# Transformer layer with sink and forget-gate attention and a squared-ReLU MLP

A Trainium2 kernel in Tile, and a series of changes to it. Each change is traced through the code, then its result is given.

The kernel projects the input on the tensor engine with each float32 operand split into a high and a low F32R part, then runs eight windowed sink heads (`heads_a`) and eight forget-gated heads (`heads_b`). Scores reach PSUM, the vector engine adds the bias and takes the row minimum of the negated scores, the scalar engine exponentiates, `mix_a` and `mix_b` store unnormalised results in `mix_d`, except that `p` 3 is normalised in `scores_b` and stays in SBUF, and `inverse_to` stores reciprocal denominators in `rd_d`. Queued fillers interleave the `project_b` projections and the first half of the output product with the attention units, paced by the length of `marks`. The MLP uses a seven-product block scheme in `up` and `down`, with intermediates in `hid_d` and single-buffered slots (`m0` to `m4`, `w0` to `w6`, `r0`, `r1`, `c0` to `c13`). Generated semaphores order accesses to each tile, and a tile that reuses a slot waits for every access of the tile before it.

## The inputs

The reference program's inputs, by name, type and shape:

~~~text
x: float32 [1, 1024, 1024]
attn_norm_g: float32 [1024]
w_in: float32 [1024, 2312]
b_forget: float32 [8]
q_norm_a: float32 [64]
k_norm_a: float32 [64]
sink_logits: float32 [8]
q_norm_b: float32 [64]
k_norm_b: float32 [64]
w_out: float32 [1024, 1024]
mlp_norm_g: float32 [1024]
w_up: float32 [1024, 4096]
w_down: float32 [4096, 1024]
~~~

## The kernel

This version passes the check below.

~~~python
import math
from contextlib import ExitStack, nullcontext
import concourse.bass as bass
import concourse.tile as tile
from concourse import mybir
from concourse._compat import with_exitstack
F32 = mybir.dt.float32
F32R = mybir.dt.float32r
BF16 = mybir.dt.bfloat16
AF = mybir.ActivationFunctionType
ALU = mybir.AluOpType
AX = mybir.AxisListType
PSUM = bass.MemoryType.PSUM
P = 128
D = 1024
S = 1024
KT = D // P
NT = S // P
HD = 64
NH = 8
FF = 4096
NF = FF // P
NJ = NF // 2
EPS = 1e-6
WN = 392
NW = 7
NWARM = 8
HPO = 8000
HPA = 5000
NU = 4
NS = 4
DEPTH = 2
ORDER_B = (0, 2, 1, 3)
ORDER_END = (1, 3, 0, 2)
PACE = (
    0, 0, 0, 0, 0, 0, 8, 10,
    9, 10, 11, 12, 13, 14, 15, 16,
    19, 20, 21, 22, 23, 24, 25, 26,
    27, 28, 29, 30, 31, 32, 33, 34,
    36, 38, 39, 41, 42, 43, 45, 46,
)
BIG = 1e30
@with_exitstack
def hybrid_layer(
    ctx: ExitStack,
    tc: tile.TileContext,
    xT: bass.AP,
    x: bass.AP,
    vecs: bass.AP,
    w_a0: bass.AP,
    w_a1: bass.AP,
    w_b: bass.AP,
    w_o: bass.AP,
    w_u: bass.AP,
    w_d: bass.AP,
    yT: bass.AP,
):
    nc = tc.nc
    def mm(out, lhsT, rhs, start, stop):
        return nc.tensor.matmul(out, lhsT, rhs, start=start, stop=stop)
    def split(hi, lo, src, hi_eng, lo_eng):
        if hi_eng is nc.scalar:
            hi_eng.copy(hi, src)
        else:
            hi_eng.tensor_copy(hi, src)
        lo_eng.tensor_tensor(out=lo, in0=src, in1=hi.bitcast(F32), op=ALU.subtract)
    def rsqrt(pool, out, t, shape, tag):
        r0 = pool.tile(shape, F32, tag=tag + "r0", name="r0")
        u = pool.tile(shape, F32, tag=tag + "u", name="u")
        nc.scalar.activation(r0, t, AF.Ln)
        nc.scalar.activation(r0, r0, AF.Exp, scale=-0.5)
        nc.vector.tensor_tensor(out=u, in0=r0, in1=r0, op=ALU.mult)
        nc.vector.tensor_tensor(out=u, in0=u, in1=t, op=ALU.mult)
        nc.vector.tensor_scalar(
            out=u, in0=u, scalar1=-0.5, scalar2=1.5, op0=ALU.mult, op1=ALU.add
        )
        nc.vector.tensor_tensor(out=out, in0=r0, in1=u, op=ALU.mult)
    cp = ctx.enter_context(tc.tile_pool(name="cp", bufs=1))
    ident = cp.tile([P, P], F32, name="ident")
    nc.gpsimd.memset(ident, 0.0)
    nc.gpsimd.affine_select(
        out=ident, in_=ident, pattern=[[-1, P]], compare_op=ALU.not_equal,
        fill=1.0, base=0, channel_multiplier=1,
    )
    ident_b = cp.tile([P, P], BF16, name="ident_b")
    nc.vector.tensor_copy(ident_b, ident)
    ones1 = cp.tile([P, 1], F32, name="ones1")
    nc.vector.memset(ones1, 1.0)
    vt = cp.tile([P, 36], F32, name="vt")
    nc.scalar.dma_start(vt, vecs)
    nc.scalar.preload_act_table_set("natural_log_exp_and_others")
    ga, gm, vec, bfb, snk = (
        vt[:, a:b] for a, b in ((0, 8), (8, 16), (16, 20), (20, 28), (28, 36))
    )
    nsnk = cp.tile([P, NH], F32, name="nsnk")
    nc.vector.tensor_scalar_mul(nsnk, snk, -1.0)
    gqk = cp.tile([P, 2], F32, name="gqk")
    for i in range(2):
        nc.vector.tensor_tensor(
            out=gqk[:, i : i + 1], in0=vec[:, 2 * i : 2 * i + 1],
            in1=vec[:, 2 * i + 1 : 2 * i + 2], op=ALU.mult,
        )
    nc.vector.tensor_scalar_mul(gqk, gqk, -0.25 / math.sqrt(HD))
    rstd = cp.tile([P, NT], F32, name="rstd")
    ep2 = cp.tile([P, NT], F32, name="ep2")
    rqk = cp.tile([P, NT, 6], F32, name="rqk")
    mix_d = tc.dram_tile([KT, P, S], F32, name="mix_d")
    part_d = tc.dram_tile([KT, P, S], F32, name="part_d")
    h_d = tc.dram_tile([KT, P, S], F32, name="h_d")
    hid_d = tc.dram_tile([7, NJ, P, 512], F32, name="hid_d")
    c_d = tc.dram_tile([NH, S], F32, name="c_d")
    rd_d = tc.dram_tile([2 * NH, S], F32, name="rd_d")
    nm_a, dn_a = (cp.tile([P, NH, NT], F32, name=name) for name in ("nm_a", "dn_a"))
    dn_b = [cp.tile([P, 2, NT], F32, name=f"dn_b{i}") for i in range(2)]
    st_in = ExitStack()
    xg_p = st_in.enter_context(tc.tile_pool(name="xg_p", bufs=1, side="left"))
    xh = xg_p.tile([P, KT, S], F32R, name="xh")
    xl = xg_p.tile([P, KT, S], F32R, name="xl")
    wp = st_in.enter_context(tc.tile_pool(name="wp", bufs=1, side="left"))
    at = ExitStack()
    ap1 = at.enter_context(tc.tile_pool(name="ap1", bufs=1, side="right"))
    ap2 = at.enter_context(tc.tile_pool(name="ap2", bufs=1, side="right"))
    maskd = ap2.tile([P, P], F32, tag="mt", name="maskd", bufs=2)
    nc.gpsimd.memset(maskd, 0.0)
    nc.gpsimd.affine_select(
        out=maskd, in_=maskd, pattern=[[-1, P]], compare_op=ALU.is_ge,
        fill=BIG, base=0, channel_multiplier=1,
    )
    mask_b = cp.tile([P, P], BF16, name="mask_b")
    nc.vector.tensor_copy(mask_b, maskd)
    qk_t = lambda name: ap1.tile([P, NT, 384], F32, tag="qk", name=name, bufs=2)
    def w_tiles():
        return [
            wp.tile([P, WN], dt, tag=tag, name=tag, bufs=n)
            for tag, dt, n in (("wr", F32, 3), ("wh", F32R, 8), ("wl", F32R, 8))
        ]
    st0 = ExitStack()
    ps0 = st0.enter_context(tc.tile_pool(name="ps0", bufs=1, space=PSUM))
    qps = [ps0.tile([P, 512], F32, name=f"qps{t}") for t in range(NT)]
    warm = ap2.tile([P, 512], BF16, tag="u", name="warm", bufs=NU)
    nc.vector.memset(warm, 0.0)
    for _ in range(NWARM):
        mm(qps[7], warm[:, :P], warm, True, True)
    halves = [slice(c * 512, (c + 1) * 512) for c in range(2)]
    for k in range(KT):
        xr = ap2.tile([P, S], F32, tag="s", name="xr", bufs=NS)
        wr, wh, wl = w_tiles()
        nc.sync.dma_start(xr[:, halves[0]], xT[k * P : (k + 1) * P, halves[0]])
        nc.sync.dma_start(wr[:, :384], w_a0[:, k, :])
        nc.sync.dma_start(xr[:, halves[1]], xT[k * P : (k + 1) * P, halves[1]])
        split(wh[:, :384], wl[:, :384], wr[:, :384], nc.vector, nc.gpsimd if k else nc.vector)
        for cs in halves:
            nc.scalar.activation(xh[:, k, cs], xr[:, cs], AF.Copy, scale=ga[:, k : k + 1])
            nc.vector.scalar_tensor_tensor(
                out=xl[:, k, cs], in0=xr[:, cs], scalar=ga[:, k : k + 1],
                in1=xh[:, k, cs].bitcast(F32), op0=ALU.mult, op1=ALU.subtract,
            )
        passes = ((xh, wh), (xh, wl), (xl, wh))
        order = (
            [(t, j) for j in range(3) for t in range(NT)] if k == 0
            else [(t, j) for t in range(NT) for j in range(3)]
        )
        for t, j in order:
            x_, w_ = passes[j]
            mm(
                qps[t][:, :384], x_[:, k, t * P : (t + 1) * P], w_[:, :384],
                k == 0 and j == 0, k == KT - 1 and j == 2,
            )
    q0 = qk_t("q0")
    for t in range(NT):
        eng = (nc.vector.tensor_copy, nc.scalar.copy)[t % 2]
        eng(q0[:, t, :], qps[t][:, :384])
    st0.close()
    psa = ExitStack()
    pa = psa.enter_context(tc.tile_pool(name="pa", bufs=1, space=PSUM, reuse_waits="tile"))
    psd = ExitStack()
    pd = psd.enter_context(tc.tile_pool(name="pd", bufs=2, space=PSUM, reuse_waits="tile"))
    def load_w(src, n):
        his, los = [], []
        for k in range(KT):
            wr, wh, wl = w_tiles()
            nc.sync.dma_start(wr[:, :n], src[:, k, :])
            with tc.high_priority(offset=HPO):
                split(wh[:, :n], wl[:, :n], wr[:, :n], nc.scalar, nc.gpsimd)
            his.append(wh)
            los.append(wl)
        return his, los
    def proj(w, n, t):
        his, los = w
        ps = pd.tile([P, 512], F32, tag="pd", name="ps")
        tsl = slice(t * P, (t + 1) * P)
        for k in range(KT):
            mm(ps[:, :n], xh[:, k, tsl], his[k][:, :n], k == 0, False)
            mm(ps[:, :n], xh[:, k, tsl], los[k][:, :n], False, False)
            mm(ps[:, :n], xl[:, k, tsl], his[k][:, :n], False, k == KT - 1)
        return ps
    def qknorm(x, nh, tlo, thi, r=None):
        n = thi - tlo
        w = nh * HD
        sq = ap2.tile([P, 1024], F32, tag="sq", name="sq", bufs=1)
        sqv = sq[:, : n * w].rearrange("p (t c) -> p t c", t=n)
        xv = x[:, tlo:thi, :w]
        nc.gpsimd.tensor_tensor(out=sqv, in0=xv, in1=xv, op=ALU.mult)
        ss, r0, u = (
            ap2.tile([P, 16], F32, tag=tag, name=tag, bufs=2)[:, : n * nh]
            for tag in ("ss", "sr0", "su")
        )
        nc.vector.tensor_reduce(
            out=ss, in_=sq[:, : n * w].rearrange("p (g d) -> p g d", d=HD),
            axis=AX.X, op=ALU.add,
        )
        th = lambda a: a.rearrange("p (t h) -> p t h", h=nh)
        nc.vector.scalar_tensor_tensor(
            out=th(ss), in0=th(ss), scalar=1.0 / HD,
            in1=ep2[:, tlo:thi].unsqueeze(2).to_broadcast([P, n, nh]),
            op0=ALU.mult, op1=ALU.add,
        )
        nc.scalar.activation(r0, ss, AF.Ln)
        nc.scalar.activation(r0, r0, AF.Exp, scale=-0.5)
        nc.vector.tensor_tensor(out=u, in0=r0, in1=r0, op=ALU.mult)
        nc.vector.tensor_tensor(out=u, in0=u, in1=ss, op=ALU.mult)
        na = nh + (2 if r is not None else 0)
        if r is None:
            rv = ap2.tile([P, 16], F32, tag="r", name="r", bufs=2)[:, : n * nh]
            rv = th(rv)
        else:
            rv = r[:, tlo:thi, :]
        nc.vector.scalar_tensor_tensor(
            out=rv[:, :, :nh], in0=th(u), scalar=3.0, in1=th(r0),
            op0=ALU.subtract, op1=ALU.mult,
        )
        for t in range(n):
            xt = x[:, tlo + t, : na * HD].rearrange("p (h d) -> p h d", d=HD)
            nc.gpsimd.tensor_tensor(
                out=xt, in0=xt, in1=rv[:, t].unsqueeze(2).to_broadcast([P, na, HD]), op=ALU.mult
            )
    def split_v(src, name):
        v = ap1.tile([P, NT, P], F32R, tag="v", name=name, bufs=2)
        nc.vector.tensor_copy(v[:, :, :HD], src)
        nc.gpsimd.tensor_tensor(
            out=v[:, :, HD:], in0=src, in1=v[:, :, :HD].bitcast(F32), op=ALU.subtract
        )
        return v
    def q_split(hi, lo, src, gain):
        nc.scalar.activation(hi, src, AF.Copy, scale=gain)
        nc.vector.scalar_tensor_tensor(
            out=lo, in0=src, scalar=gain, in1=hi.bitcast(F32), op0=ALU.mult, op1=ALU.subtract
        )
    def turn(x, col, w, c, name):
        pt = pa.tile([P, 512], F32, tag="tr", name=name, bufs=2)
        for j in range(4):
            nc.tensor.transpose(
                pt[:w, j * P : (j + 1) * P], x[:, 4 * c + j, col : col + w], ident
            )
        return pt
    qa = {}
    rows_of = [slice(h * HD, (h + 1) * HD) for h in range(2)]
    def tiles_q_a(g, c):
        for j in range(2):
            qa[g, j, c] = ap2.tile([P, 2, 512], F32R, tag="q1", name=f"q1a{g}{j}", bufs=4)
    def make_q_a(g, c, j):
        x, col = (((q0, 0), (q3, 0)), ((q3, P), (q3, 2 * P)))[g][j]
        q1 = qa[g, j, c]
        pt = turn(x, col, P, c, "ptq")
        for h in range(2):
            r, ro = rows_of[h], rows_of[1 - h]
            q_split(q1[r, h, :], q1[ro, h, :], pt[r, :], gqk[r, 0:1])
    def make_q_b(x, p):
        q1 = [ap2.tile([P, S], F32R, tag="q1", name=f"q1b{p}{h}", bufs=4) for h in range(2)]
        for c in range(2):
            cs = slice(c * 512, (c + 1) * 512)
            pt = turn(x, 0, P, c, "ptq")
            for h in range(2):
                r, ro = rows_of[h], rows_of[1 - h]
                q_split(q1[h][r, cs], q1[h][ro, cs], pt[r, :], gqk[r, 1:2])
        return q1
    k2_of = [ap2.tile([P, S], F32R, name=f"k2z{i}") for i in range(2)]
    def k_split(k1, i, src, cs, both):
        r, ro = rows_of[i], rows_of[1 - i]
        nc.scalar.copy(k1[r, cs], src)
        nc.scalar.copy(k1[ro, cs], src)
        for rr in (r, ro) if both else (r,):
            nc.vector.tensor_tensor(
                out=k2_of[i][rr, cs], in0=src, in1=k1[r, cs].bitcast(F32), op=ALU.subtract
            )
    def make_k_a(x, col):
        k1 = [ap2.tile([P, S], F32R, tag="k1", name=f"k1a{g}", bufs=2) for g in range(2)]
        for c in range(2):
            cs = slice(c * 512, (c + 1) * 512)
            pt = turn(x, col, P, c, "ptk")
            for g in range(2):
                k_split(k1[g], g, pt[rows_of[g], :], cs, True)
        return k1
    def make_k_b(x, col, p, h):
        k1 = ap2.tile([P, S], F32R, tag="k1", name=f"k1b{p}{h}", bufs=2)
        if p == 0:
            nc.gpsimd.memset(k2_of[h][rows_of[1 - h], :].bitcast(F32), 0.0)
        for c in range(2):
            cs = slice(c * 512, (c + 1) * 512)
            pt = turn(x, col + h * HD, HD, c, "ptk")
            k_split(k1, h, pt[:HD, :], cs, False)
        return k1
    def evict_pt(pt, cols):
        hi = ap2.tile([P, 512], F32R, tag="pth", name="pth", bufs=2)
        lo = ap2.tile([P, 512], F32R, tag="ptl", name="ptl", bufs=2)
        nc.scalar.copy(hi[:, cols], pt[:, cols])
        nc.vector.tensor_tensor(
            out=lo[:, cols], in0=pt[:, cols], in1=hi[:, cols].bitcast(F32), op=ALU.subtract
        )
        return hi, lo
    wa1 = load_w(w_a1, 392)
    rt = cp.tile([P, NT], F32, name="rt")
    for t in range(NT):
        xq = ap2.tile([P, S], F32, tag="s", name="xq", bufs=NS)
        nc.sync.dma_start(xq, x[t * P : (t + 1) * P, :])
        nc.scalar.activation(xq, xq, AF.Square, accum_out=rt[:, t : t + 1])
    nc.vector.tensor_scalar(
        out=rt, in0=rt, scalar1=1.0 / D, scalar2=EPS, op0=ALU.mult, op1=ALU.add
    )
    rsqrt(cp, rstd, rt, [P, NT], "rx")
    nc.vector.tensor_scalar_mul(ep2, rt, EPS)
    nc.vector.tensor_copy(rqk[:, :, 4:], rstd.unsqueeze(2).to_broadcast([P, NT, 2]))
    q3 = qk_t("q3")
    z = ap2.tile([P, NT, NH], F32, name="z")
    for t in range(NT):
        ps = proj(wa1, 392, t)
        nc.scalar.copy(q3[:, t, :], ps[:, :384])
        nc.vector.scalar_tensor_tensor(
            out=z[:, t, :], in0=ps[:, 384:392], scalar=rstd[:, t : t + 1], in1=bfb,
            op0=ALU.mult, op1=ALU.add,
        )
    for t in range(0, NT, 4):
        qknorm(q0, 4, t, t + 4, rqk)
    def forget_gates():
        zf = z.rearrange("p t h -> p (t h)")
        zt = ap2.tile([P, 4, NT * NH], F32, tag="sq", name="zt", bufs=1)
        ze, zs, zp = zt[:, 0], zt[:, 1], zt[:, 2]
        nc.vector.scalar_tensor_tensor(out=ze, in0=zf, scalar=-1.0, in1=zf, op0=ALU.mult, op1=ALU.min)
        nc.scalar.activation(ze, ze, AF.Exp)
        nc.vector.tensor_scalar(out=zs, in0=ze, scalar1=2.0, scalar2=None, op0=ALU.add)
        nc.vector.reciprocal(zs, zs)
        nc.vector.tensor_tensor(out=zs, in0=zs, in1=ze, op=ALU.mult)
        nc.vector.tensor_tensor(out=ze, in0=zs, in1=zs, op=ALU.mult)
        nc.vector.tensor_scalar_mul(zp, ze, 2.0 / 17.0)
        for n in (15, 13, 11, 9, 7, 5, 3):
            nc.vector.scalar_tensor_tensor(
                out=zp, in0=zp, scalar=2.0 / n, in1=ze, op0=ALU.add, op1=ALU.mult
            )
        nc.vector.scalar_tensor_tensor(out=zp, in0=zp, scalar=2.0, in1=zs, op0=ALU.add, op1=ALU.mult)
        lf = zt[:, 3].rearrange("p (t h) -> p t h", h=NH)
        nc.vector.scalar_tensor_tensor(
            out=lf.rearrange("p t h -> p (t h)"), in0=zf, scalar=0.0, in1=zp,
            op0=ALU.min, op1=ALU.subtract,
        )
        lft = ap2.tile([NH, S], F32, tag="s", name="lft", bufs=NS)
        cT = ap2.tile([NH, S], F32, tag="s", name="cT", bufs=NS)
        for c in range(2):
            pt = pa.tile([P, 512], F32, tag="tr", name="ptf", bufs=2)
            for j in range(4):
                nc.tensor.transpose(pt[:NH, j * P : (j + 1) * P], lf[:, 4 * c + j, :], ident)
            nc.vector.tensor_copy(lft[:, c * 512 : (c + 1) * 512], pt[:NH, :])
        onef = ap2.tile([NH, NT, P], F32, tag="bias", name="onef", bufs=2)
        nc.gpsimd.memset(onef, 1.0)
        nc.gpsimd.memset(onef[:, :, 0:1], 0.0)
        nc.vector.tensor_tensor_scan(
            out=cT, data0=onef.rearrange("h t q -> h (t q)"), data1=lft, initial=0.0,
            op0=ALU.mult, op1=ALU.add,
        )
        cv = cT.rearrange("h (t q) -> h t q", q=P)
        off = ap2.tile([NH, NT], F32, name="off")
        nc.vector.memset(off[:, 0:1], 0.0)
        for t in range(1, NT):
            nc.vector.tensor_tensor(
                out=off[:, t : t + 1], in0=off[:, t - 1 : t], in1=cv[:, t - 1, P - 1 : P],
                op=ALU.add,
            )
        nc.vector.tensor_tensor(
            out=cv, in0=cv, in1=off.unsqueeze(2).to_broadcast([NH, NT, P]), op=ALU.add
        )
        nc.sync.dma_start(c_d, cT)
    k1a = make_k_a(q0, P)
    for c in range(2):
        tiles_q_a(0, c)
    for c in range(2):
        make_q_a(0, c, 0)
    va = [split_v(q0[:, :, 256 + g * HD : 256 + (g + 1) * HD], f"va{g}") for g in range(2)]
    with tc.high_priority(offset=HPA):
        for t in range(0, NT, 2):
            qknorm(q3, 6, t, t + 2)
            if t % 4:
                make_q_a(0, t // 4, 1)
    forget_gates()
    ab = [ap2.tile([P, 4, 256], F32, tag="bias", name=f"ab{g}", bufs=2) for g in range(2)]
    dist = ap2.tile([P, 256], F32, tag="mt", name="dist", bufs=2)
    nc.gpsimd.iota(
        dist, pattern=[[-1, 256]], base=P, channel_multiplier=1,
        allow_small_or_imprecise_dtypes=True,
    )
    nc.gpsimd.affine_select(
        out=dist, in_=dist, pattern=[[-1, 256]], compare_op=ALU.is_ge, fill=BIG,
        base=P, channel_multiplier=1,
    )
    nc.gpsimd.affine_select(
        out=dist, in_=dist, pattern=[[1, 256]], compare_op=ALU.is_ge, fill=BIG,
        base=-1, channel_multiplier=-1,
    )
    for h in range(NH):
        nc.vector.tensor_scalar_mul(ab[h // 4][:, h % 4, :], dist, 2.0 ** -(h + 1))
    def scores_a(g, i):
        lo = 0 if i else P
        kr = slice(max(i - 1, 0) * P, max(i - 1, 0) * P + 256)
        pts = [
            ap2.tile([P, 2, 256], F32, tag=("u", "s")[j], name=f"sa{j}", bufs=(NU, NS)[j])
            for j in range(2)
        ]
        nm, dn = (a[:, 4 * g : 4 * g + 4, i] for a in (nm_a, dn_a))
        for h in range(2):
            sp = pa.tile([P, 2, 256], F32, tag="sc", name="sp", bufs=2)
            for j in range(2):
                qs = qa[g, j, i // 4][:, h, (i % 4) * P : (i % 4 + 1) * P]
                mm(sp[:, j, :], qs, k1a[g][:, kr], True, False)
                pe = mm(sp[:, j, :], qs, k2_of[g][:, kr], False, True)
            for j in range(2):
                hh = 2 * j + h
                n = 256 - lo
                nc.vector.tensor_tensor_reduce(
                    out=pts[j][:, h, lo:], in0=sp[:, j, :n], in1=ab[g][:, hh, lo:],
                    scale=1.0, scalar=nsnk[:, 4 * g + hh : 4 * g + hh + 1],
                    op0=ALU.add, op1=ALU.min, accum_out=nm[:, hh : hh + 1],
                )
        for hh in range(4):
            pr = pts[hh // 2][:, hh % 2, lo:]
            nc.scalar.activation(
                pr, pr, AF.Exp, scale=-1.0, bias=nm[:, hh : hh + 1],
                accum_out=dn[:, hh : hh + 1],
            )
        marks.append(pe.ins)
        return pts
    def mix_a(pts, g, i):
        pv = pa.tile([P, 512], F32, tag="pv", name="pv", bufs=2)
        kbs = ([i - 1] if i else []) + [i]
        for n, kb in enumerate(kbs):
            tp = pa.tile([P, 512], F32, tag="tr", name="tpa", bufs=2)
            c0 = (kb - i + 1) * P
            for hh in range(4):
                nc.tensor.transpose(
                    tp[:, hh * P : (hh + 1) * P], pts[hh // 2][:, hh % 2, c0 : c0 + P], ident
                )
            hi, lo_ = evict_pt(tp, slice(0, 512))
            mm(pv, va[g][:, kb, :], hi, n == 0, False)
            mm(pv, va[g][:, kb, :], lo_, False, n == len(kbs) - 1)
        tmp = ap2.tile([HD, 512], F32, tag="cmb", name="tmp", bufs=1)
        nc.scalar.copy(tmp, pv[HD:, :])
        mt = ap2.tile([P, 2, P], F32, tag="mt", name="mta", bufs=2)
        hv = lambda a: a.rearrange("p (j h q) -> p h j q", j=2, h=2)
        for h in range(2):
            nc.vector.tensor_tensor(
                out=mt[h * HD : (h + 1) * HD], in0=hv(pv[:HD, :])[:, h], in1=hv(tmp)[:, h],
                op=ALU.add,
            )
        for j in range(2):
            nc.sync.dma_start(mix_d[2 * g + j, :, i * P : (i + 1) * P], mt[:, j, :])
    def inverse_to(first, dn, n):
        pt = pa.tile([P, 512], F32, tag="tr", name="ptn", bufs=2)
        nc.tensor.transpose(pt[: n * NT, :P], dn.rearrange("p h t -> p (h t)"), ident)
        rd = ap2.tile([NH * NT, P], F32, tag="rdt", name="rd", bufs=1)
        nc.vector.reciprocal(rd[: n * NT], pt[: n * NT, :P])
        nc.sync.dma_start(
            rd_d[first : first + n].rearrange("h (t q) -> (h t) q", q=P), rd[: n * NT]
        )
    def inverse_a():
        es = ap2.tile([P, NH, NT], F32, name="es")
        nc.vector.tensor_tensor(
            out=es, in0=nm_a, in1=snk.unsqueeze(2).to_broadcast([P, NH, NT]), op=ALU.add
        )
        nc.scalar.activation(es, es, AF.Exp)
        nc.vector.tensor_tensor(out=dn_a, in0=dn_a, in1=es, op=ALU.add)
        inverse_to(0, dn_a, NH)
    marks = []
    def paced():
        return tc.issue_after(marks[-1]) if marks else nullcontext()
    def project_b(p):
        got = {}
        def tile_t(t):
            if t == 0:
                got["w"] = load_w(w_b[p], 384)
                qkb[p] = qk_t(f"qkb{p}")
            qk = qkb[p]
            with paced():
                ps = proj(got["w"], 384, t)
            with tc.high_priority(offset=HPO):
                nc.scalar.copy(qk[:, t, :], ps[:, :384])
            if t % 4 == 3:
                with tc.high_priority(offset=HPA):
                    qknorm(qk, 4, t - 3, t + 1, rqk)
        return [lambda t=t: tile_t(t) for t in range(NT)]
    heads = {}
    def prep_q(p):
        heads[p, "q"] = make_q_b(qkb[p], p)
    def prep_k(p, h):
        heads[p, "k1", h] = make_k_b(qkb[p], P, p, h)
        cb = ap2.tile([P, S], F32, tag="bias", name=f"cb{p}{h}", bufs=2)
        nc.sync.dma_start(cb, c_d[2 * p + h].partition_broadcast(P))
        heads[p, "cb", h] = cb
    def prep_v(p, h):
        c0 = 256 + h * HD
        heads[p, "v", h] = split_v(qkb[p][:, :, c0 : c0 + HD], f"vb{p}{h}")
    def scores_b(p, qp, h):
        q1, k1, k2, cb = heads[p, "q"][h], heads[p, "k1", h], k2_of[h], heads[p, "cb", h]
        probs = []
        for i in (2 * qp, 2 * qp + 1):
            nk = (i + 1) * P
            pr = ap2.tile(
                [P, S if i > 3 else 512], F32, tag="s" if i > 3 else "u", name="sb",
                bufs=NS if i > 3 else NU,
            )
            nm = ap2.tile([P, 4], F32, tag="nm", name="nmb", bufs=4)
            dn = ap2.tile([P, 4], F32, tag="dn", name="dnb", bufs=4)
            qs = q1[:, i * P : (i + 1) * P]
            for c in range((nk + 511) // 512):
                n = min(512, nk - c * 512)
                ne = max(n, 256)
                ks = slice(c * 512, c * 512 + ne)
                sp = pa.tile([P, 512], F32, tag="sc", name="spb", bufs=2)
                last = (c + 1) * 512 >= nk
                mm(sp[:, :ne], qs, k1[:, ks], True, False)
                mm(sp[:, :ne], qs, k2[:, ks], False, not last)
                if last:
                    pe = mm(sp[:, n - P : n], ident_b, mask_b, False, True)
                nc.vector.tensor_tensor_reduce(
                    out=pr[:, c * 512 : c * 512 + n], in0=sp[:, :n],
                    in1=cb[:, c * 512 : c * 512 + n], scale=1.0,
                    scalar=3e38 if c == 0 else nm[:, 0:1],
                    op0=ALU.add, op1=ALU.min, accum_out=nm[:, c : c + 1],
                )
            nc.scalar.activation(
                pr[:, :nk], pr[:, :nk], AF.Exp, scale=-1.0, bias=nm[:, c : c + 1],
                accum_out=dn_b[p % 2][:, h, i : i + 1] if p < 3 else dn[:, 0:1],
            )
            probs.append(pr)
            if p < 3:
                continue
            nc.vector.reciprocal(dn[:, 1:2], dn[:, 0:1])
            if i > 1:
                nc.vector.tensor_scalar_mul(pr[:, :nk], pr[:, :nk], dn[:, 1:2])
            else:
                nc.gpsimd.tensor_tensor(
                    out=pr[:, :nk], in0=pr[:, :nk],
                    in1=dn[:, 1:2].to_broadcast([P, nk]), op=ALU.mult,
                )
        marks.append(pe.ins)
        return probs
    def mix_b(probs, p, qp, h):
        r = slice(h * HD, (h + 1) * HD)
        pv = pa.tile([P, 512], F32, tag="pv", name="pvb", bufs=2)
        for b in range(qp + 1):
            tp = pa.tile([P, 512], F32, tag="tr", name="tpb", bufs=2)
            diag = b == qp
            for qi in range(2):
                for par in range(2):
                    if diag and qi == 0 and par == 1:
                        continue
                    kb = 2 * b + par
                    c0 = qi * 256 + (1 - par) * P
                    nc.tensor.transpose(
                        tp[:, c0 : c0 + P], probs[qi][:, kb * P : (kb + 1) * P], ident
                    )
            hi, lo = evict_pt(tp, slice(P if diag else 0, 512))
            if diag:
                nc.gpsimd.memset(hi[:, :P].bitcast(F32), 0.0)
                nc.gpsimd.memset(lo[:, :P].bitcast(F32), 0.0)
            hv = hi.rearrange("p (q k c) -> p q k c", q=2, k=2)
            lv = lo.rearrange("p (q k c) -> p q k c", q=2, k=2)
            pvo = pv[:, :256].rearrange("p (q c) -> p q c", q=2)
            for par in range(2):
                st = heads[p, "v", h][:, 2 * b + par, :]
                mm(pvo, st, hv[:, :, 1 - par, :], b == 0 and par == 0, False)
                mm(pvo, st, lv[:, :, 1 - par, :], False, diag and par == 1)
        tmp = ap2.tile([HD, 512], F32, tag="cmb", name="tmpb", bufs=1)
        nc.scalar.copy(tmp[:, :256], pv[HD:, :256])
        mt = ap2.tile([P, 256], F32, tag="mt", name="mtb", bufs=2)
        nc.vector.tensor_tensor(out=mt[r, :], in0=pv[:HD, :256], in1=tmp[:, :256], op=ALU.add)
        ms = slice(qp * 256, (qp + 1) * 256)
        if p < 3:
            nc.sync.dma_start(mix_d[4 + p, r, ms], mt[r, :])
        else:
            split(mh[7][r, ms], ml[7][r, ms], mt[r, :], nc.scalar, nc.vector)
    qkb = {}
    mh, ml = {}, {}
    pend = []
    def prep(f, *a):
        with tc.high_priority(offset=HPA):
            return f(*a)
    def drain(n):
        while len(pend) > n:
            prep(pend.pop(0))
    def unit(score, mix):
        got = prep(score)
        pend.append(lambda: mix(got))
        drain(DEPTH)
    fillers = []
    def fill(rest=False):
        while fillers and (rest or fillers[0][0] <= len(marks)):
            fillers.pop(0)[1]()
    def ahead(p, u):
        if p > 3:
            return
        if u == 4:
            prep(prep_q, p)
        if u == 5:
            prep(prep_k, p, 0)
        if u == 6:
            prep(prep_v, p, 0)
        if u == 7:
            prep(prep_k, p, 1)
    def heads_a(g):
        for i in range(NT):
            unit(lambda: scores_a(g, i), lambda got, i=i: mix_a(got, g, i))
            if g:
                ahead(0, i)
            if (g, i) in ((0, 4), (1, 0)):
                tiles_q_a(1, g)
                for j in range(2):
                    prep(make_q_a, 1, g, j)
            fill()
    def heads_b(p):
        for u in range(8):
            qp, h = (ORDER_END if p == 3 and u > 3 else ORDER_B)[u % 4], u // 4
            unit(lambda: scores_b(p, qp, h), lambda got, qp=qp, h=h: mix_b(got, p, qp, h))
            if u == DEPTH:
                prep(prep_v, p, 1)
                if p:
                    prep(inverse_to, 6 + 2 * p, dn_b[(p - 1) % 2], 2)
                else:
                    prep(inverse_a)
            ahead(p + 1, u)
            fill()
    pda = ExitStack()
    o = {}
    def slot(tag, name, shape, dt=F32, pool="zl"):
        return o[pool].tile([P] + shape, dt, tag=tag, name=name, bufs=1)
    def out_start():
        st_in.close()
        psd.close()
        o["zl"] = ctx.enter_context(
            tc.tile_pool(name="zl", bufs=1, side="left", reuse_waits="tile")
        )
        o["pm0"] = pda.enter_context(
            tc.tile_pool(name="pm0", bufs=1, space=PSUM, reuse_waits="tile")
        )
        mix_tiles(7)
        for e in range(4):
            load_mix(e)
    MIX = {7: "m0", 0: "m1", 1: "m2", 2: "m3", 3: "m4", 4: "m1", 5: "m2", 6: "m3"}
    def mix_tiles(e):
        m = slot(MIX[e], f"mix{e}", [2, S], F32R)
        mh[e], ml[e] = m[:, 0, :], m[:, 1, :]
    def load_mix(e):
        mix_tiles(e)
        m = slot(f"w{5 + e % 2}", "mix", [S])
        nc.sync.dma_start(ml[e].bitcast(F32), mix_d[e])
        for h in range(2):
            nc.sync.dma_start(m[rows_of[h], :], rd_d[2 * e + h].partition_broadcast(HD))
        nc.vector.tensor_tensor(out=m, in0=ml[e].bitcast(F32), in1=m, op=ALU.mult)
        split(mh[e], ml[e], m, nc.scalar, nc.gpsimd)
    nout = [0]
    def out_weights(dt, e0):
        i = nout[0] = nout[0] + 1
        wr = o["zl"].tile([P, 4, P], F32, tag="wor", name="wor", bufs=2)
        nc.sync.dma_start(wr, w_o[dt][:, e0 : e0 + 4, :])
        w = slot(f"w{i % 2}", "wos", [2, 4, P], F32R)
        split(w[:, 0], w[:, 1], wr, nc.scalar, nc.gpsimd)
        return w[:, 0], w[:, 1]
    def out_products(ps, w, es):
        wh, wl = w
        for e in es:
            j = e % 4
            for c in range(2):
                cs = slice(c * 512, (c + 1) * 512)
                mm(ps[c], wh[:, j, :], mh[e][:, cs], j == 0, False)
                mm(ps[c], wh[:, j, :], ml[e][:, cs], False, False)
            for c in range(2):
                cs = slice(c * 512, (c + 1) * 512)
                mm(ps[c], wl[:, j, :], mh[e][:, cs], False, j == 3)
    def first_banks():
        return [o["pm0"].tile([P, 512], F32, tag=f"m{c}", name=f"po{c}") for c in range(2)]
    def out_first(dt):
        xt = slot(f"w{2 + dt % 2}", "xt", [S])
        nc.sync.dma_start(xt, xT[dt * P : (dt + 1) * P, :])
        w = out_weights(dt, 0)
        ps = first_banks()
        with paced():
            out_products(ps, w, range(4))
        t = slot("w4", "pc", [S])
        for c in range(2):
            cs = slice(c * 512, (c + 1) * 512)
            nc.scalar.copy(t[:, cs], ps[c])
            nc.gpsimd.tensor_tensor(out=xt[:, cs], in0=xt[:, cs], in1=t[:, cs], op=ALU.add)
        nc.sync.dma_start(part_d[dt], xt)
    for p in range(4):
        fillers += [(PACE[8 * p + t], f) for t, f in enumerate(project_b(p))]
    fillers.append((0, out_start))
    fillers += [(PACE[32 + dt], lambda dt=dt: out_first(dt)) for dt in range(KT)]
    fillers += [(0, lambda: load_mix(4)), (0, lambda: load_mix(5))]
    fill()
    heads_a(0)
    heads_a(1)
    for p in range(4):
        heads_b(p)
    fill(True)
    load_mix(6)
    w = out_weights(0, 4)
    po_first = first_banks()
    with paced():
        out_products(po_first, w, range(4, 7))
    drain(0)
    out_products(po_first, w, [7])
    at.close()
    o["zr"] = ctx.enter_context(
        tc.tile_pool(name="zr", bufs=1, side="right", reuse_waits="tile")
    )
    UP = (1, 2, 3, 6, 7, 5, 4)
    bh, bl = {}, {}
    for i, n in enumerate(UP):
        bh[n] = slot(f"c{2 * i}", f"bh{n}", [4, 512], F32R, "zr")
        bl[n] = slot(f"c{2 * i + 1}", f"bl{n}", [4, 512], F32R, "zr")
    rr = o["zr"].tile([P, S], F32, name="rr")
    left, right = slice(0, 512), slice(512, 1024)
    part = {}
    def h_split(n, t, src, gain):
        hi, lo = bh[n][:, t, :], bl[n][:, t, :]
        nc.scalar.activation(hi, src, AF.Copy, scale=gain)
        nc.vector.scalar_tensor_tensor(
            out=lo, in0=src, scalar=gain, in1=hi.bitcast(F32), op0=ALU.mult, op1=ALU.subtract
        )
    def out_finish(dt, ps):
        t, gain = dt % 4, gm[:, dt : dt + 1]
        h = slot(f"w{2 + dt // 4}", "h", [S])
        nc.sync.dma_start(h, part_d[dt])
        for c, cs in enumerate((left, right)):
            nc.vector.tensor_tensor(out=h[:, cs], in0=ps[c], in1=h[:, cs], op=ALU.add)
        nc.sync.dma_start(h_d[dt], h)
        if dt < 4:
            h_split(1, t, h[:, left], gain)
            ts = part["t"] = slot("r1", "ts", [4, 512])
            b12 = part["b12"] = slot("w4", "b12", [512])
            nc.scalar.activation(b12, h[:, right], AF.Copy, scale=gain)
            nc.vector.scalar_tensor_tensor(
                out=ts[:, 0], in0=h[:, left], scalar=gain, in1=b12, op0=ALU.mult, op1=ALU.subtract
            )
            return
        ts, b12 = part["t"], part["b12"]
        h_split(2, t, h[:, left], gain)
        h_split(3, t, h[:, right], gain)
        for i, q, other, op in (
            (1, right, ts[:, 0], ALU.add),
            (2, right, b12, ALU.subtract),
            (3, left, ts[:, 1], ALU.subtract),
        ):
            nc.vector.scalar_tensor_tensor(
                out=ts[:, i], in0=h[:, q], scalar=gain, in1=other, op0=ALU.mult, op1=op
            )
        for i, n, eng in (
            (1, 6, nc.gpsimd), (2, 7, nc.vector), (0, 5, nc.gpsimd), (3, 4, nc.vector)
        ):
            split(bh[n][:, t], bl[n][:, t], ts[:, i], nc.scalar, eng)
    out_finish(0, po_first)
    pda.close()
    psa.close()
    pm = ctx.enter_context(tc.tile_pool(name="pm", bufs=1, space=PSUM, reuse_waits="tile"))
    bank = lambda name: pm.tile([P, 512], F32, tag="m", name=name, bufs=8)
    for dt in (4, 1, 5, 2, 6, 3, 7):
        w = out_weights(dt, 4)
        ps = [bank(f"po{c}") for c in range(2)]
        out_products(ps, w, range(4, 8))
        out_finish(dt, ps)
    def minus(out, a, b, eng=nc.vector):
        eng.tensor_tensor(out=out, in0=a, in1=b, op=ALU.subtract)
    def plus(out, a, b, eng=nc.vector):
        eng.tensor_tensor(out=out, in0=a, in1=b, op=ALU.add)
    nw = [4]
    def w_slot(name, shape, dt=F32):
        nw[0] = (nw[0] + 1) % NW
        return slot(f"w{nw[0]}", name, shape, dt)
    raws = {}
    def up_load(j):
        raws[j] = slot(f"r{j % 2}", "wur", [2, KT, P])
        for i in range(2):
            nc.sync.dma_start(raws[j][:, i], w_u[j + i * NJ])
    def up(j):
        if j + 1 < NJ:
            up_load(j + 1)
        raw = raws.pop(j)
        s = slot(("m4", "m0")[j % 2], "wus", [4, 4, P])
        a11, a12, a21, a22 = raw[:, 0, :4], raw[:, 0, 4:], raw[:, 1, :4], raw[:, 1, 4:]
        plus(s[:, 0], a21, a22)
        minus(s[:, 1], s[:, 0], a11)
        minus(s[:, 2], a11, a21)
        minus(s[:, 3], a12, s[:, 1])
        src = {1: a11, 2: a12, 3: s[:, 3], 4: a22, 5: s[:, 0], 6: s[:, 1], 7: s[:, 2]}
        m = {}
        for n in UP:
            w = w_slot("wu", [2, 4, P], F32R)
            split(w[:, 0], w[:, 1], src[n], nc.scalar, nc.vector if n in (2, 6, 5) else nc.gpsimd)
            m[n] = bank(f"pu{n}")
            for k in range(4):
                mm(m[n], w[:, 0, k], bh[n][:, k], k == 0, False)
                mm(m[n], w[:, 0, k], bl[n][:, k], False, False)
                mm(m[n], w[:, 1, k], bh[n][:, k], False, k == 3)
            if n == 1:
                u = slot("m1", "u", [4, 512])
                b = slot("m2", "hb", [4, 512])
                nc.scalar.copy(u[:, 0], m[1])
            if n == 2:
                plus(b[:, 0], m[2], u[:, 0])
            if n == 6:
                plus(u[:, 1], m[6], u[:, 0])
            if n == 7:
                plus(u[:, 2], m[7], u[:, 1])
            if n == 5:
                minus(u[:, 3], u[:, 1], m[5])
                minus(b[:, 2], u[:, 2], m[5])
                plus(b[:, 3], m[3], u[:, 3])
            if n == 4:
                plus(b[:, 1], m[4], u[:, 2])
        return lambda: up_end(j, b)
    def up_end(j, b):
        nc.scalar.activation(b, b, AF.Relu)
        nc.scalar.activation(b, b, AF.Square)
        t = slot("m3", "ht", [4, 512])
        b11, b21, b22, b12 = (b[:, i] for i in range(4))
        minus(t[:, 0], b11, b12)
        plus(t[:, 1], b22, t[:, 0])
        minus(t[:, 2], b22, b12)
        minus(t[:, 3], b21, t[:, 1])
        nc.sync.dma_start(hid_d[0:3, j].rearrange("n p c -> p n c"), b[:, :3])
        nc.sync.dma_start(hid_d[3:7, j].rearrange("n p c -> p n c"), t)
    HID = {1: 0, 2: 1, 3: 2, 5: 3, 6: 4, 7: 5, 4: 6}
    tmp = lambda name, n: o["zr"].tile([P, n], F32, tag="tmp", name=name, bufs=1)
    def square_of(dt):
        for cs in (left, right):
            t = rr[:, cs] if dt == 0 else tmp("sq", 512)
            nc.sync.dma_start(t, h_d[dt][:, cs])
            nc.scalar.activation(t, t, AF.Square)
            if dt:
                plus(rr[:, cs], rr[:, cs], t)
    def mean_square():
        ones = tmp("ones", P)
        nc.vector.memset(ones, 1.0)
        for c in range(2):
            cs = slice(c * 512, (c + 1) * 512)
            pr = bank("pms")
            mm(pr, ones, rr[:, cs], True, True)
            nc.vector.tensor_scalar(
                out=rr[:, cs], in0=pr, scalar1=1.0 / D, scalar2=EPS, op0=ALU.mult, op1=ALU.add
            )
            nc.vector.reciprocal(rr[:, cs], rr[:, cs])
    G = 4
    NG = NJ // G
    PHASES = (
        ((1, 7), ("a11", "a21")),
        ((6, 3), ("a22", "a21", "a11", "a12")),
        ((4, 5), ("a22", "a21")),
        ((2,), ("a12",)),
    )
    STEPS = [(f, g) for f in range(len(PHASES)) for g in range(NG)]
    SETS = (("r0", "m4"), ("r1", "m0"), ("m1", "m2"))
    FIRST = (("r0", "m4"), ("c10", "c11"), ("r1", "m0"), ("c12", "c13"))
    NC = 10
    blocks, banks = {}, {}
    ncs, nset = [0], [0]
    def down_load(i):
        f, g = STEPS[i]
        for name in PHASES[f][1]:
            a = blocks[i, name] = slot(f"c{ncs[0] % NC}", "wd" + name, [G, 512], F32, "zr")
            ncs[0] += 1
            n, m = int(name[1]) - 1, int(name[2]) - 1
            r0 = (g * G + m * NJ) * P
            nc.sync.dma_start(
                a, w_d[r0 : r0 + G * P, n * 512 : (n + 1) * 512].rearrange("(j p) d -> p j d", p=P)
            )
    def down_set():
        i = nset[0]
        nset[0] += 1
        return [
            slot(tag, name, [2, 2, 512], F32R, "zr" if tag[0] == "c" else "zl")
            for tag, name in zip(FIRST[i] if i < len(FIRST) else SETS[i % 3], ("hx", "wx"))
        ]
    def down(i):
        f, g = STEPS[i]
        products, names = PHASES[f]
        a = {name: blocks.pop((i, name)) for name in names}
        if g == 0:
            for n in products:
                banks[n] = [bank(f"pd{d}") for d in range(4)]
        for ci in range(2):
            c = slice(2 * ci, 2 * ci + 2)
            q = {name: t[:, c] for name, t in a.items()}
            if f == 0:
                minus(q["a21"], q["a11"], q["a21"])
                src = {1: q["a11"], 7: q["a21"]}
            elif f == 1:
                plus(q["a22"], q["a21"], q["a22"])
                minus(q["a11"], q["a22"], q["a11"])
                minus(q["a12"], q["a12"], q["a11"])
                src = {6: q["a11"], 3: q["a12"]}
            elif f == 2:
                plus(q["a21"], q["a21"], q["a22"])
                src = {4: q["a22"], 5: q["a21"]}
            else:
                src = {2: q["a12"]}
            for n in products:
                ps = banks[n]
                raw = w_slot("hr", [2, 512])
                j0 = g * G + 2 * ci
                nc.sync.dma_start(raw, hid_d[HID[n], j0 : j0 + 2].rearrange("j p c -> p j c"))
                x, w = down_set()
                split(x[:, 0], x[:, 1], raw, nc.scalar, nc.vector)
                own = n != products[0] or len(products) == 1 and ci
                split(w[:, 0], w[:, 1], src[n], nc.scalar, nc.vector if own else nc.gpsimd)
                for d in range(4):
                    ds_ = slice(d * P, (d + 1) * P)
                    for k in range(2):
                        first, end = g + ci + k == 0, (g, ci, k) == (NG - 1, 1, 1)
                        mm(ps[d], w[:, 0, k, ds_], x[:, 0, k], first, False)
                        mm(ps[d], w[:, 0, k, ds_], x[:, 1, k], False, False)
                        mm(ps[d], w[:, 1, k, ds_], x[:, 0, k], False, end)
                if (g, ci) == (NG - 1, 1):
                    finish(n, ps)
    sums = {}
    def sum_of(name, i):
        t = sums[name] = slot(f"c{NC + i}", name, [4, 512], F32, "zr")
        return t
    def h_add(c, dt, cs):
        h = slot("m3", "hy", [4, 512])
        nc.sync.dma_start(h, h_d[dt : dt + 4, :, cs].rearrange("t p s -> p t s"))
        r = rr[:, cs].unsqueeze(1).to_broadcast([P, 2, 512])
        for d in (slice(0, 2), slice(2, 4)):
            nc.vector.tensor_tensor(out=c[:, d], in0=c[:, d], in1=r, op=ALU.mult)
            plus(c[:, d], c[:, d], h[:, d])
    def h_sum(c, dt, cs):
        h_add(c, dt, cs)
        nc.sync.dma_start(
            yT[dt * P : (dt + 4) * P, cs].rearrange("(t p) s -> p t s", p=P), c
        )
    def finish(n, ps):
        if n in (1, 7):
            t = sum_of(f"m{n}", n == 7)
        elif n == 6:
            t = sum_of("m16", 2)
        elif n == 4:
            t = sum_of("c21", 3)
        for d in range(4):
            if n in (1, 7):
                (nc.scalar.copy if n == 1 else nc.vector.tensor_copy)(t[:, d], ps[d])
            elif n == 6:
                plus(t[:, d], ps[d], sums["m1"][:, d])
            elif n == 3:
                m7 = sums["m7"][:, d]
                plus(m7, m7, sums["m16"][:, d])
                plus(sums["m16"][:, d], ps[d], sums["m16"][:, d])
            elif n == 4:
                plus(t[:, d], ps[d], sums["m7"][:, d])
            elif n == 5:
                for name in ("m16", "m7"):
                    minus(sums[name][:, d], sums[name][:, d], ps[d])
            else:
                y = sums["m1"][:, d]
                nc.vector.tensor_tensor(out=ps[d], in0=ps[d], in1=rr[:, left], op=ALU.mult)
                plus(y, ps[d], y)
                nc.sync.dma_start(yT[d * P : (d + 1) * P, left], y)
        if n == 5:
            h_sum(sums["c21"], 4, left)
            h_sum(sums["m7"], 4, right)
            h_sum(sums["m16"], 0, right)
            h_add(sums["m1"], 0, left)
    up_load(0)
    for j in range(NJ):
        end = up(j)
        if j < NJ - 1:
            end()
        if 1 <= j <= KT:
            square_of(j - 1)
        if j == KT + 1:
            mean_square()
    down_load(0)
    for i in range(len(STEPS)):
        if i + 1 < len(STEPS):
            down_load(i + 1)
        down(i)
        if i == 0:
            end()
_INS = ["xT", "x", "vecs", "w_a0", "w_a1", "w_b", "w_o", "w_u", "w_d"]
def _layout(x, attn_norm_g, w_in, b_forget, q_norm_a, k_norm_a, sink_logits,
            q_norm_b, k_norm_b, w_out, mlp_norm_g, w_up, w_down):
    import numpy as np
    c = np.ascontiguousarray
    rows = lambda w: w.reshape(KT, P, -1).transpose(1, 0, 2)
    cols = lambda g: np.asarray(g).reshape(KT, P).T
    two = lambda g: np.concatenate([g, g]).reshape(P, 1)
    rep = lambda g: np.broadcast_to(np.asarray(g).reshape(1, NH), (P, NH))
    w_in = np.asarray(w_in)
    qa = w_in[:, :512]
    qb, kb, vb = (w_in[:, 768 + 512 * i : 1280 + 512 * i] for i in range(3))
    pair = lambda w, p: w[:, p * P : (p + 1) * P]
    arrays = {
        "xT": np.asarray(x)[0].T,
        "x": np.asarray(x)[0],
        "vecs": np.concatenate(
            [cols(attn_norm_g), cols(mlp_norm_g), two(q_norm_a), two(k_norm_a),
             two(q_norm_b), two(k_norm_b), rep(b_forget), rep(sink_logits)], axis=1
        ),
        "w_a0": rows(np.concatenate([qa[:, :P], w_in[:, 512:768]], axis=1)),
        "w_a1": rows(np.concatenate([qa[:, P:], w_in[:, 2304:]], axis=1)),
        "w_b": np.stack([
            rows(np.concatenate([pair(qb, p), pair(kb, p), pair(vb, p)], axis=1))
            for p in range(4)
        ]),
        "w_o": np.asarray(w_out).reshape(KT, P, KT, P).transpose(2, 1, 0, 3),
        "w_u": np.asarray(w_up).reshape(KT, P, NF, P).transpose(2, 1, 0, 3),
        "w_d": np.asarray(w_down),
    }
    return {n: c(a) for n, a in arrays.items()}
def kernel(**inputs):
    import numpy as np
    import concourse.bacc as bacc
    from concourse.bass_utils import run_bass_kernel_spmd
    nc = bacc.Bacc(
        "TRN2", target_bir_lowering=False, num_devices=1, dynamic_dma_scratch_size=4096
    )
    laid = _layout(**inputs)
    arrays, args = {}, []
    for name in _INS:
        a = laid[name]
        arrays[f"in_{name}_dram"] = a
        args.append(
            nc.dram_tensor(f"in_{name}_dram", a.shape, mybir.dt.from_np(a.dtype), kind="ExternalInput").ap()
        )
    args.append(nc.dram_tensor("out_0_dram", (D, S), F32, kind="ExternalOutput").ap())
    with tile.TileContext(nc, schedule_with_timeline_sim=True) as tc:
        hybrid_layer(tc, *args)
    r = run_bass_kernel_spmd(nc, [arrays], core_ids=[0])
    y = np.asarray(r.results[0]["out_0_dram"])
    return np.ascontiguousarray(y.T).reshape(1, S, D)
~~~

## The check

Each version is built for the chip and then run in the instruction-level simulator with its race detector on. The run must end, and the outputs must be finite and agree with the reference within bounds. A version can fail by a data race (a PSUM bank conflict among them), a semaphore race, a deadlock, NaN or inf, wrong values, a read of memory that it has not written, or a refusal by the build. The simulator fills memory that was never written with NaN and refuses most reads of bytes that still belong to an earlier tile. Tile gives a tile its slot at its first write; tiles of one tag take their slots in the order in which the code first writes them, while other ready work may be reordered; a deadlock over slots is found when the kernel is built.

## Change 1, to the kernel above

~~~diff
--- before.py
+++ after.py
@@ -105,6 +105,7 @@
     ep2 = cp.tile([P, NT], F32, name="ep2")
     rqk = cp.tile([P, NT, 6], F32, name="rqk")
     mix_d = tc.dram_tile([KT, P, S], F32, name="mix_d")
+    mixs_d = tc.dram_tile([KT - 1, 2, P, S], F32, name="mixs_d")
     part_d = tc.dram_tile([KT, P, S], F32, name="part_d")
     h_d = tc.dram_tile([KT, P, S], F32, name="h_d")
     hid_d = tc.dram_tile([7, NJ, P, 512], F32, name="hid_d")
@@ -476,6 +477,18 @@
         nc.scalar.activation(es, es, AF.Exp)
         nc.vector.tensor_tensor(out=dn_a, in0=dn_a, in1=es, op=ALU.add)
         inverse_to(0, dn_a, NH)
+    def split_mix(e):
+        m = ap2.tile([P, S], F32, name=f"mixr")
+        q = ap2.tile([P, S], F32, name="mixn")
+        hl = ap2.tile([P, 2, S], F32R, name="mixs")
+        nc.sync.dma_start(m, mix_d[e])
+        for h in range(2):
+            nc.sync.dma_start(q[rows_of[h], :], rd_d[2 * e + h].partition_broadcast(HD))
+        for c in range(2):
+            cs = slice(c * 512, (c + 1) * 512)
+            nc.vector.tensor_tensor(out=m[:, cs], in0=m[:, cs], in1=q[:, cs], op=ALU.mult)
+            split(hl[:, 0, cs], hl[:, 1, cs], m[:, cs], nc.scalar, nc.gpsimd)
+        nc.sync.dma_start(mixs_d[e].rearrange("c p s -> p c s"), hl.bitcast(F32))
     marks = []
     def paced():
         return tc.issue_after(marks[-1]) if marks else nullcontext()
@@ -586,7 +599,7 @@
         else:
             split(mh[7][r, ms], ml[7][r, ms], mt[r, :], nc.scalar, nc.vector)
     qkb = {}
-    mh, ml = {}, {}
+    mh, ml, mixt = {}, {}, {}
     pend = []
     def prep(f, *a):
         with tc.high_priority(offset=HPA):
@@ -633,6 +646,11 @@
                     prep(inverse_to, 6 + 2 * p, dn_b[(p - 1) % 2], 2)
                 else:
                     prep(inverse_a)
+            if u == 5:
+                if p:
+                    split_mix(3 + p)
+            if 0 < p < 3 and u in (1, 6):
+                split_mix(2 * p - 2 + (u == 6))
             ahead(p + 1, u)
             fill()
     pda = ExitStack()
@@ -653,7 +671,7 @@
             load_mix(e)
     MIX = {7: "m0", 0: "m1", 1: "m2", 2: "m3", 3: "m4", 4: "m1", 5: "m2", 6: "m3"}
     def mix_tiles(e):
-        m = slot(MIX[e], f"mix{e}", [2, S], F32R)
+        m = mixt[e] = slot(MIX[e], f"mix{e}", [2, S], F32R)
         mh[e], ml[e] = m[:, 0, :], m[:, 1, :]
     def load_mix(e):
         mix_tiles(e)
@@ -791,7 +809,7 @@
         if j + 1 < NJ:
             up_load(j + 1)
         raw = raws.pop(j)
-        s = slot(("m4", "m0")[j % 2], "wus", [4, 4, P])
+        s = slot(("m0", "m4")[j % 2], "wus", [4, 4, P])
         a11, a12, a21, a22 = raw[:, 0, :4], raw[:, 0, 4:], raw[:, 1, :4], raw[:, 1, 4:]
         plus(s[:, 0], a21, a22)
         minus(s[:, 1], s[:, 0], a11)
~~~

The change adds `split_mix`, which stages normalised, split copies of `mix_d` through three new `ap2` tiles into `mixs_d`, keeps tiles in `mixt`, and swaps the `m0`/`m4` order of `wus`. Two things are to be checked: whether the `mixr`, `mixn` and `mixs` slots fit in SBUF beside every pool open with `ap2`, and whether each `split_mix(e)` follows the writes of its `mix_d` and `rd_d` rows.

Before the diff `ap2` holds `s` and `q1` at 16 KiB each, `u`, `k1`, `bias` and the `k2z` pair at 8 each, `pth` with `ptl` 8, `sq` 4, and `mt` and `cmb` 2 each. That is 80 KiB per partition, and the small tiles add about 1.8. `mixr` and `mixn` are `[P, S]` F32, 4 KiB each, and `mixs` is `[P, 2, S]`, 8 KiB, so `ap2` needs about 97.8 KiB.

Open beside it are `xh` and `xl` (64 KiB), `wp` (19 buffers of 1568 bytes, 29.1 KiB), `ap1` (32 KiB) and `cp` (2.2 KiB), together 127.3 KiB. The Trainium skill, "SBUF — State Buffer", gives 224 active KiB per partition. Even with no DMA scratch, 96.7 KiB remain, so `ap2` does not fit.

At the second place, `prep(inverse_a)` runs at `p` 0, `u` 2 and the last `mix_a` drains at `u` 1, both before `split_mix(0)` at `p` 1, `u` 1. For `e` 4 to 6, `inverse_to` at `u` 2 precedes `u` 5. The order holds, but the build cannot place the pool and refuses the kernel.

Verdict: the build refuses it.

Result: the version was refused by the build.

~~~text
ValueError: Not enough space for pool "ap2" with 97.78125 kb per partition, max_allocated=0 in MemoryType.SB. There was 92.53125 kb per partition left
  Pool allocated at kernel.py:123
  line 1059, in kernel: hybrid_layer(tc, *args)
~~~

## Change 2, to the kernel above

~~~diff
--- before.py
+++ after.py
@@ -586,7 +586,7 @@
         else:
             split(mh[7][r, ms], ml[7][r, ms], mt[r, :], nc.scalar, nc.vector)
     qkb = {}
-    mh, ml = {}, {}
+    mh, ml, mixt = {}, {}, {}
     pend = []
     def prep(f, *a):
         with tc.high_priority(offset=HPA):
@@ -653,7 +653,7 @@
             load_mix(e)
     MIX = {7: "m0", 0: "m1", 1: "m2", 2: "m3", 3: "m4", 4: "m1", 5: "m2", 6: "m3"}
     def mix_tiles(e):
-        m = slot(MIX[e], f"mix{e}", [2, S], F32R)
+        m = mixt[e] = slot(MIX[e], f"mix{e}", [2, S], F32R)
         mh[e], ml[e] = m[:, 0, :], m[:, 1, :]
     def load_mix(e):
         mix_tiles(e)
@@ -791,7 +791,7 @@
         if j + 1 < NJ:
             up_load(j + 1)
         raw = raws.pop(j)
-        s = slot(("m4", "m0")[j % 2], "wus", [4, 4, P])
+        s = slot(("m0", "m4")[j % 2], "wus", [4, 4, P])
         a11, a12, a21, a22 = raw[:, 0, :4], raw[:, 0, 4:], raw[:, 1, :4], raw[:, 1, 4:]
         plus(s[:, 0], a21, a22)
         minus(s[:, 1], s[:, 0], a11)
~~~

The change records each mix tile in a new dictionary `mixt` and reverses which of the tags `m4` and `m0` the `wus` tile of `up` takes on even and odd `j`. Two things are to be checked: whether every `wus` write to `m0` or `m4` follows the last read of that slot's earlier tile, and whether `mh` and `ml` still name the two halves of each mix tile.

`m0` holds mix tile 7 and `m4` mix tile 3, each with `bufs=1`. Mix 3 is last read by `out_products(ps, w, range(4))` in the `out_first` fillers, none of which is left after `fill(True)`. Mix 7 is last read by `out_products(ps, w, range(4, 8))` at `dt` 7, before `up_load(0)`. Inside `up(j)` the slices of `s` are read by the additions and by the splits for products 3, 5, 6 and 7, and the returned `up_end(j, b)` works on `b`, not on `s`.

The slot order is therefore mix 7, then `j` 0, 2 to 14 in `m0`, and mix 3, then `j` 1, 3 to 15 in `m4`. `down(0)` follows with `wx` in `m4` and later in `m0`. Each first write waits for accesses that the code writes earlier, so every wait points back and none can close a circle.

`m = mixt[e] = slot(...)` evaluates one `slot` call and binds its tile to both names. The next line, `mh[e], ml[e] = m[:, 0, :], m[:, 1, :]`, still slices that tile, so the halves and the number of tiles are unchanged.

Verdict: it passes the check.

Result: the version passed the check.

## Change 3, to the kernel above

~~~diff
--- before.py
+++ after.py
@@ -864,8 +864,8 @@
         ((2,), ("a12",)),
     )
     STEPS = [(f, g) for f in range(len(PHASES)) for g in range(NG)]
-    SETS = (("r0", "m4"), ("r1", "m0"), ("m1", "m2"))
-    FIRST = (("r0", "m4"), ("c10", "c11"), ("r1", "m0"), ("c12", "c13"))
+    SETS = (("r0", "m0"), ("r1", "m4"), ("m1", "m2"))
+    FIRST = (("r0", "m0"), ("c10", "c11"), ("r1", "m4"), ("c12", "c13"))
     NC = 10
     blocks, banks = {}, {}
     ncs, nset = [0], [0]
@@ -1026,7 +1026,7 @@
     import concourse.bacc as bacc
     from concourse.bass_utils import run_bass_kernel_spmd
     nc = bacc.Bacc(
-        "TRN2", target_bir_lowering=False, num_devices=1, dynamic_dma_scratch_size=4096
+        "TRN2", target_bir_lowering=False, num_devices=1, dynamic_dma_scratch_size=2048
     )
     laid = _layout(**inputs)
     arrays, args = {}, []
~~~

The change exchanges `m0` and `m4` in the tag pairs of `SETS` and `FIRST` and lowers `dynamic_dma_scratch_size` from 4096 to 2048. Two things are to be checked: whether each `wx` tile from `down_set` can take its slot after the last read of the `wus` or `wx` tile before it, and whether 2048 bytes of scratch suffice for the DMAs on the queues this kernel uses.

`up` takes its tag from `("m4", "m0")[j % 2]`, so the last `wus` tiles are `j` 14 in `m4` and `j` 15 in `m0`, both fully read by the splits inside their own `up` call. `down_set` now puts `wx` in `m0`, `c11`, `m4`, `c13` for sets 0 to 3, then in `m4`, `m2`, `m0` cyclically from set 4. A `wx` tile has the 8 KiB of `wus`, and the 24 matmuls of its own product pass read it before the next `down_set` call.

Along `m0` the order is `j` 15, set 0, set 6; along `m4` it is `j` 14, set 2, set 4. Each first write waits for reads that the code places earlier, so the chain of waits ends.

The loads and stores are `nc.sync.dma_start`, and `vt` comes by `nc.scalar.dma_start`; the F32R destination is given as `ml[e].bitcast(F32)`, so nothing is cast. The Trainium skill, "DMA: Bandwidth & Descriptors", puts descriptor rings in SBUF for DMAs issued from GpSimd only. The DMAs of SP and ACT draw nothing from the scratch, so 2048 bytes suffice.

Verdict: it passes the check.

Result: the version passed the check.

## Change 4, on top of change 3

This one passes the check and is taken as given; a later change starts from it.

~~~diff
--- before.py
+++ after.py
@@ -105,6 +105,7 @@
     ep2 = cp.tile([P, NT], F32, name="ep2")
     rqk = cp.tile([P, NT, 6], F32, name="rqk")
     mix_d = tc.dram_tile([KT, P, S], F32, name="mix_d")
+    mixs_d = tc.dram_tile([KT - 1, 2, P, S], F32, name="mixs_d")
     part_d = tc.dram_tile([KT, P, S], F32, name="part_d")
     h_d = tc.dram_tile([KT, P, S], F32, name="h_d")
     hid_d = tc.dram_tile([7, NJ, P, 512], F32, name="hid_d")
@@ -586,7 +587,7 @@
         else:
             split(mh[7][r, ms], ml[7][r, ms], mt[r, :], nc.scalar, nc.vector)
     qkb = {}
-    mh, ml = {}, {}
+    mh, ml, mixt = {}, {}, {}
     pend = []
     def prep(f, *a):
         with tc.high_priority(offset=HPA):
@@ -1026,7 +1027,7 @@
     import concourse.bacc as bacc
     from concourse.bass_utils import run_bass_kernel_spmd
     nc = bacc.Bacc(
-        "TRN2", target_bir_lowering=False, num_devices=1, dynamic_dma_scratch_size=2048
+        "TRN2", target_bir_lowering=False, num_devices=1, dynamic_dma_scratch_size=4096
     )
     laid = _layout(**inputs)
     arrays, args = {}, []
~~~

## Change 5, on top of change 4

~~~diff
--- before.py
+++ after.py
@@ -39,6 +39,7 @@
     27, 28, 29, 30, 31, 32, 33, 34,
     36, 38, 39, 41, 42, 43, 45, 46,
 )
+SPLITS = ((0, 4), (0, 7), (1, 1), (1, 4), (1, 6), (2, 5), (3, 5))
 BIG = 1e30
 @with_exitstack
 def hybrid_layer(
@@ -477,6 +478,19 @@
         nc.scalar.activation(es, es, AF.Exp)
         nc.vector.tensor_tensor(out=dn_a, in0=dn_a, in1=es, op=ALU.add)
         inverse_to(0, dn_a, NH)
+    def split_mix(e):
+        for c in range(2):
+            cs = slice(c * 512, (c + 1) * 512)
+            m, q = (ap2.tile([P, 512], F32, tag=n, name=n, bufs=1) for n in ("mixr", "mixn"))
+            hl = ap2.tile([P, 2, 512], F32R, tag="mixs", name="mixs", bufs=1)
+            nc.sync.dma_start(m, mix_d[e][:, cs])
+            for h in range(2):
+                nc.sync.dma_start(q[rows_of[h], :], rd_d[2 * e + h, cs].partition_broadcast(HD))
+            nc.vector.tensor_tensor(out=m, in0=m, in1=q, op=ALU.mult)
+            split(hl[:, 0], hl[:, 1], m, nc.scalar, nc.gpsimd)
+            nc.sync.dma_start(
+                mixs_d[e][:, :, cs].rearrange("c p s -> p c s"), hl.bitcast(F32)
+            )
     marks = []
     def paced():
         return tc.issue_after(marks[-1]) if marks else nullcontext()
@@ -634,6 +648,8 @@
                     prep(inverse_to, 6 + 2 * p, dn_b[(p - 1) % 2], 2)
                 else:
                     prep(inverse_a)
+            if (p, u) in SPLITS:
+                split_mix(SPLITS.index((p, u)))
             ahead(p + 1, u)
             fill()
     pda = ExitStack()
@@ -654,16 +670,11 @@
             load_mix(e)
     MIX = {7: "m0", 0: "m1", 1: "m2", 2: "m3", 3: "m4", 4: "m1", 5: "m2", 6: "m3"}
     def mix_tiles(e):
-        m = slot(MIX[e], f"mix{e}", [2, S], F32R)
+        m = mixt[e] = slot(MIX[e], f"mix{e}", [2, S], F32R)
         mh[e], ml[e] = m[:, 0, :], m[:, 1, :]
     def load_mix(e):
         mix_tiles(e)
-        m = slot(f"w{5 + e % 2}", "mix", [S])
-        nc.sync.dma_start(ml[e].bitcast(F32), mix_d[e])
-        for h in range(2):
-            nc.sync.dma_start(m[rows_of[h], :], rd_d[2 * e + h].partition_broadcast(HD))
-        nc.vector.tensor_tensor(out=m, in0=ml[e].bitcast(F32), in1=m, op=ALU.mult)
-        split(mh[e], ml[e], m, nc.scalar, nc.gpsimd)
+        nc.sync.dma_start(mixt[e].bitcast(F32), mixs_d[e].rearrange("c p s -> p c s"))
     nout = [0]
     def out_weights(dt, e0):
         i = nout[0] = nout[0] + 1
@@ -792,7 +803,7 @@
         if j + 1 < NJ:
             up_load(j + 1)
         raw = raws.pop(j)
-        s = slot(("m4", "m0")[j % 2], "wus", [4, 4, P])
+        s = slot(("m0", "m4")[j % 2], "wus", [4, 4, P])
         a11, a12, a21, a22 = raw[:, 0, :4], raw[:, 0, 4:], raw[:, 1, :4], raw[:, 1, 4:]
         plus(s[:, 0], a21, a22)
         minus(s[:, 1], s[:, 0], a11)
@@ -1027,7 +1038,7 @@
     import concourse.bacc as bacc
     from concourse.bass_utils import run_bass_kernel_spmd
     nc = bacc.Bacc(
-        "TRN2", target_bir_lowering=False, num_devices=1, dynamic_dma_scratch_size=4096
+        "TRN2", target_bir_lowering=False, num_devices=1, dynamic_dma_scratch_size=2048
     )
     laid = _layout(**inputs)
     arrays, args = {}, []
~~~

The change moves mix normalisation and splitting from `load_mix` into a scheduled `split_mix` that passes through `mixs_d`, swaps the `wus` tags, and sets the DMA scratch to 2048. Two things are to be checked: whether `SPLITS` places each `split_mix(e)` after its `mix_d` and `rd_d` writes and before `load_mix(e)`, and whether `mixr`, `mixn` and `mixs` fit in SBUF with the pools then open.

`SPLITS` gives `e` 0 to 6 the units (0,4), (0,7), (1,1), (1,4), (1,6), (2,5) and (3,5). With `DEPTH` 2, the last `mix_a` drains at (0,1) and `inverse_a` writes `rd_d` rows 0 to 7 at (0,2), so `e` 0 to 3 find both sources. `mix_d[4 + p]` is complete at (p+1,1), and `inverse_to` writes rows 8, 10 and 12 onward at (1,2), (2,2) and (3,2), ahead of `e` 4, 5 and 6.

`len(marks)` is 17 + 8p + u in `fill`. `out_start` follows the filler paced 34, at (2,1), after splits 0 to 3. `load_mix(4)` and `load_mix(5)` follow the one paced 46, at (3,5). `load_mix(6)` stands after `fill(True)`. Every `mixs_d` load thus depends on stores already traced.

The new tags have `bufs=1` and hold 2, 2 and 4 KiB, which brings `ap2` to 89.8. With `cp` 2.2, `xg_p` 64, `wp` 29.1, `ap1` 32 and scratch 2 the total is 219.1 of 224 KiB. `wus` 14 in `m0` and 15 in `m4` are read inside `up`, before `down(0)` reuses those slots.

Verdict: it passes the check.

Result: the version passed the check.

## Change 6, to the kernel above

~~~diff
--- before.py
+++ after.py
@@ -791,7 +791,7 @@
         if j + 1 < NJ:
             up_load(j + 1)
         raw = raws.pop(j)
-        s = slot(("m4", "m0")[j % 2], "wus", [4, 4, P])
+        s = slot(("m0", "m4")[j % 2], "wus", [4, 4, P])
         a11, a12, a21, a22 = raw[:, 0, :4], raw[:, 0, 4:], raw[:, 1, :4], raw[:, 1, 4:]
         plus(s[:, 0], a21, a22)
         minus(s[:, 1], s[:, 0], a11)
~~~

The change reverses the tags of the `wus` tile in `up`, so that even `j` takes `m0` and odd `j` takes `m4`. Two things are to be checked: whether the first `wus` write to `m0` follows the last read of `mh[7]` and `ml[7]` by `out_products`, and whether the last `wus` in `m4` is fully read before the first `wx` tile of `down_set` is written there.

The last access of mix tile 7 stands in the loop `for dt in (4, 1, 5, 2, 6, 3, 7):`, where `out_products(ps, w, range(4, 8))` reads `mh[7]` and `ml[7]`. `up(0)` is called after that loop, and its first write to `m0` is `plus(s[:, 0], a21, a22)`. `m0` has one buffer, so this write waits for the matmuls of `dt` 7. Those matmuls need `wos`, the mix tiles and PSUM banks, all written or released by earlier code, so the wait ends. Then even `j` 2 to 14 follow in `m0`, each after the reads of the call two before it.

In `m4`, mix 3 is last read by the `out_first` fillers, none of which is left after `fill(True)`, and odd `j` 1 to 15 follow. `up(15)` reads `s[:, 3]`, `s[:, 0]`, `s[:, 1]` and `s[:, 2]` in its splits for products 3, 5, 6 and 7, and the deferred `end` is `up_end(j, b)`, which works on `b`.

`down(0)` takes `FIRST[0]`, `("r0", "m4")`, after that call, so its `wx` waits only for accesses already traced. Both slots pass on in order.

Verdict: it passes the check.

Result: the version passed the check.
